# A change to a kernel

A Trainium2 kernel in raw Bass. Each change is traced through the code before it is run; then its result is given, and at the end why.

## The inputs

From the reference program:

~~~python
D_MODEL = 2048
BATCH = 1
SEQ = 256
DEPTH = 2
CHUNK = 64
N_MIXERS = 4
HEAD_DIM = 128
MIX_HEADS = D_MODEL // HEAD_DIM
DIFF_QK_DIM = HEAD_DIM // 2
Q_BLOCK = 128
N_BUCKETS = 32
BUCKET_MAX_DIST = 128
GMLP_WIDTH = D_MODEL
GMLP_BLOCK = 128
GMLP_GROUPS = MIX_HEADS
SWA_WINDOW = 128
SWA_WINDOW_CHUNKS = SWA_WINDOW // CHUNK
SWA_KV_HEADS = MIX_HEADS // 4
SSM_WIDTH = D_MODEL // 2
SSM_GROUP = 16
SSM_GROUPS = SSM_WIDTH // SSM_GROUP
SSM_STATE = 64
MEM_LEN = 256
MEM_HEADS = 4
MEM_WIDTH = MEM_HEADS * HEAD_DIM
FFN_HIDDEN = ((8 * D_MODEL // 3 + 255) // 256) * 256
A_PROJ = 2 * MIX_HEADS * 2 * DIFF_QK_DIM + MIX_HEADS * HEAD_DIM
A_OUT = MIX_HEADS * HEAD_DIM
B_PROJ = 2 * GMLP_WIDTH
B_OUT = GMLP_WIDTH
C_PROJ = (MIX_HEADS + 2 * SWA_KV_HEADS) * HEAD_DIM
C_OUT = MIX_HEADS * HEAD_DIM
D_PROJ = SSM_WIDTH
D_OUT = SSM_WIDTH
EPS = 1e-6
kernel_name = 'hybrid_chunk_causal_trunk'
~~~

The reference program's inputs, by name, type and shape:

~~~text
x: float32 [1, 256, 2048]
mem: float32 [1, 256, 2048]
rel_bias: float32 [32, 16]
norm_mix_g: float32 [2, 2048]
norm_mem_g: float32 [2, 2048]
norm_ffn_g: float32 [2, 2048]
mem_w_kv: float32 [2, 2048, 1024]
mem_q_norm_g: float32 [2, 128]
mem_k_norm_g: float32 [2, 128]
ffn_w_gate: float32 [2, 2048, 5632]
ffn_w_up: float32 [2, 2048, 5632]
ffn_w_down: float32 [2, 5632, 2048]
a_w_in: float32 [1, 2048, 6656]
a_w_out: float32 [1, 2560, 2048]
a_q_norm_g: float32 [1, 64]
a_k_norm_g: float32 [1, 64]
a_lambda_q1: float32 [1, 64]
a_lambda_k1: float32 [1, 64]
a_lambda_q2: float32 [1, 64]
a_lambda_k2: float32 [1, 64]
a_subln_g: float32 [1, 128]
b_w_in: float32 [1, 2048, 4608]
b_w_out: float32 [1, 2560, 2048]
b_ln_g: float32 [1, 2048]
b_ln_b: float32 [1, 2048]
b_w_s: float32 [1, 16, 128, 128]
b_b_s: float32 [1, 16, 128]
c_w_in: float32 [0, 2048, 3584]
c_w_out: float32 [0, 2560, 2048]
c_q_norm_g: float32 [0, 128]
c_k_norm_g: float32 [0, 128]
c_sinks: float32 [0, 16]
d_w_in: float32 [0, 2048, 1536]
d_w_out: float32 [0, 1536, 2048]
d_lambda_re: float32 [0, 64, 64]
d_lambda_im: float32 [0, 64, 64]
d_log_dt: float32 [0, 64]
d_B_re: float32 [0, 64, 64, 16]
d_B_im: float32 [0, 64, 64, 16]
d_C_re: float32 [0, 64, 16, 64]
d_C_im: float32 [0, 64, 16, 64]
d_D: float32 [0, 64, 16]
d_glu_w: float32 [0, 1024, 2048]
d_glu_b: float32 [0, 2048]
~~~

## The kernel

This version passes the check below. Parts that the changes do not touch are left out, as marked.

~~~python
# ... lines 1 to 3 stand in the diff
import concourse.bass as bass
from concourse import mybir
F32 = mybir.dt.float32
F32R = mybir.dt.float32r
ALU = mybir.AluOpType
ACT = mybir.ActivationFunctionType
AX = mybir.AxisListType
P = 128
D = 2048
SEQ = 256
TOK = SEQ // P
MEM = 256
BLOCK = 512
KT = D // P
# ... lines 18 to 21 left out
FFN = 5632
FT = FFN // P
OT = (D + MEM_HEADS * HD) // P
CHUNK_KT = 2
RING = 4
QT = D // BLOCK
HPB = BLOCK // HD
# ... lines 29 to 35 left out
IN_CHUNKS = KT // CHUNK_KT
OUT_CHUNKS = OT // CHUNK_KT
DOWN_CHUNKS = FT // CHUNK_KT
PAIRS = FFN // BLOCK
A_XQ = 3 * QT
B_XQ = 2 * QT
ROW_MEM, ROW_MIX, ROW_FFN = 0, 2 * KT, 4 * KT
# ... lines 43 to 62 left out
AHEAD = 3
HOOK = 4
CROSS_HOOK = 7
class Plan:
    def __init__(self, units, sevens=(), tail=0):
        self.units, self.sevens = units, sevens
        self.seq = [(u, g) for u in range(units - tail) for g in range(2)]
        self.seq += [(u, g) for g in range(2) for u in range(units - tail, units)]
        self.first = tuple(2 * u for u in sevens)
        self.second = tuple(2 * u + 1 for u in sevens)
        self.after = tuple(2 * u + 2 for u in sevens)
GATE_UP, GATE_UP_FIRST = Plan(IN_CHUNKS, (2, 4, 6)), Plan(IN_CHUNKS, (4, 6))
GATE_UP_LATE, GATE_UP_LAST = Plan(IN_CHUNKS, (2, 6)), Plan(IN_CHUNKS)
LATE = (FT - 4 * HPB) // HPB + 1
GATE_UP_PARTS = tuple(u // 2 for u in GATE_UP.sevens)
MIX_PLACE = {2: 2, 4: 0, 6: 1}
MIX_SPLIT = (4, 6, 2)
GATE_HOOK = 3
PAIR_CHUNKS = 2 * IN_CHUNKS
# ... lines 82 to 87 stand in the diff
DOWN_DONE_T = DOWN_DONE + 2
TURN_PAIRS = 2
APPLY = 2
PIECES = KT // CHUNK_KT
WARMING = (5, 5)
CATCH_UP = (6, 7)
CROSS_UNITS = [(2 * pair, t) for t in range(TOK) for pair in range(MEM_HEADS // 2)]
# ... lines 95 to 100 left out
def unit_steps(at, count, every, transpose_at, output_at):
    def unit(offset):
        n = (at - offset) // every
        return n if (at - offset) % every == 0 and 0 <= n < count else None
# ... lines 105 to 119 left out
def bucket_runs():
    b = t5_bucket(np.arange(REL - 1) - (2 * P - 1))
    runs, start = [], 0
    for r in range(1, REL):
        if r == REL - 1 or b[r] != b[start]:
            runs.append((int(b[start]), start, r))
            start = r
    return runs
class Tally:
    def __init__(self, per_turn):
        self.n = {k: 0 for k in per_turn}
        self.per_turn, self.turn = per_turn, None
    def add(self, name, by=1):
        self.n[name] += by
    def at(self, name, more=0):
        n = self.n[name] + more
        if self.turn is None or self.per_turn[name] == 0:
            return n
        return self.turn * self.per_turn[name] + n
    def enter(self, turn):
        self.turn, self.before = turn, dict(self.n)
    def leave(self, turns):
        for k, per in self.per_turn.items():
            assert self.n[k] - self.before[k] in (0, per), (k, self.n[k] - self.before[k])
            if self.n[k] == self.before[k]:
                continue
            self.n[k] += (turns - 1) * per
        self.turn = None
def trunk(nc, x, mem, rel_bias, norm_mix_g, norm_mem_g, norm_ffn_g, mem_w_kv, mem_q_norm_g,
# ... lines 149 to 152 left out
    with ctx:
        sem = lambda name: ctx.enter_context(nc.semaphore(name))
        sb = lambda name, shape, dt=F32: ctx.enter_context(nc.sbuf_tensor(name, shape, dt))
        x_res = sb("x_res", [P, TOK, D])
        raw = sb("raw", [P, RING, CHUNK_KT, BLOCK])
        w_hi = sb("w_hi", [P, RING, CHUNK_KT, BLOCK], F32R)
        w_lo = sb("w_lo", [P, RING, CHUNK_KT, BLOCK], F32R)
# ... lines 160 to 237 left out
        def buffers(pair):
            if pair >= LATE:
                return [gate_up_sums[0]] * len(GATE_UP_LATE.sevens)
            if pair == 0:
                return [gate_up_sums[1], gate_up_sums[0]]
            return [gate_up_sums[(pair + i) % 2] for i in range(len(GATE_UP.sevens))]
        def plan_of(pair):
            return GATE_UP_FIRST if pair == 0 else GATE_UP if pair < LATE else GATE_UP_LATE if pair < PAIRS - 1 else GATE_UP_LAST
# ... lines 246 to 260 left out
        raw_loaded = [sem(f"raw_loaded{s}") for s in range(RING)]
        hi_ready = sem("hi_ready")
        chunk_split = sem("chunk_split")
# ... lines 264 to 281 left out
        sums = sem("sums")
# ... lines 283 to 290 left out
        step = sem("step")
# ... lines 292 to 305 left out
        first_token_done = sem("first_token_done")
        weights_summed = sem("weights_summed")
        sums_hi = sem("sums_hi")
        sums_split = sem("sums_split")
        sums_used = sem("sums_used")
# ... lines 311 to 323 stand in the diff
        def ring_place(tally):
            n = tally.n["chunk"]
            ring_turn = n // RING
            if tally.turn is not None:
                ring_turn = tally.turn * (tally.per_turn["chunk"] // RING) + ring_turn
            return ring_turn, n % RING
# ... lines 330 to 336 left out
        def pair_banks(pair, first, last):
            sets = [(first, first + 1, O_BANKS, O_BANKS + 1), (last, last + 1, T_BANKS, T_BANKS + 1)]
            return sets[pair % 2], sets[1 - pair % 2]
# ... lines 340 to 343 left out
        def columns(j):
            return slice(j * BLOCK, (j + 1) * BLOCK)
        STREAM_GAIN = (ROW_FFN, ROW_MIX + KT, ROW_FFN + KT)
        ROOTS = [(TOK, N_MEM), (TOK * HPB, None), (TOK, N_MIX0), (TOK * HPB, None), (TOK * HPB, None)]
        for group in range(QT):
            if group >= 2:
                ROOTS.append((TOK * HPB, None))
            ROOTS += [(TOK * BLOCK // QK, None)] * 2
        ROOTS += [(TOK * HPB, None)] * 2
        ROOTS += [(TOK, N_FFN0), (TOK, N_MIX1), (TOK * HPB, None), (TOK, N_LN), (TOK, N_FFN1)]
        GIVEN = {norm: q + 1 for q, (_, norm) in enumerate(ROOTS) if norm is not None}
# ... lines 355 to 357 left out
        def layer_steps(layer, b, cross_step, diff_step):
            if b in ((2, 3), (3, 4))[layer]:
                return (lambda c: cross_step(IN_CHUNKS * (b - 2 - layer) + c)) if cross_step else None, CROSS_HOOK
            if layer == 0 and b >= 4:
                group, third = divmod(b - 4, 3)
                return (lambda c: diff_step(group, IN_CHUNKS * third + c)), DIFF_HOOKS[third]
# ... lines 364 to 368 left out
                return [("outputs", (b - 7) // 3)]
            return []
        SPARE_BLOCK = ("stream", 2)
        DOWN_LAST = ("stream", 2 * QT - 1)
        block = ctx.enter_context(nc.Block())
# ... lines 374 to 386 stand in the diff
                for c in chunks:
                    load(ktiles(w), c * CHUNK_KT, b * BLOCK)
            mem_t = mem[0].rearrange("(t p) n -> p t n", p=P)
            def load_memory(i):
                part = slice(i * CHUNK_KT * P, (i + 1) * CHUNK_KT * P)
                sp.dma_start(side[:, :, part], mem_t[:, :, part]).then_inc(mem_loaded[i], 16)
# ... lines 393 to 397 left out
            for row, count, source in ((ROW_MIX, 2 * KT, norm_mix_g.rearrange("l (k p) -> (l k) p", p=P)),
# ... lines 399 to 401 left out
                sp.dma_start(table[row:row + count, :], source).then_inc(table_loaded, 16)
            for i in range(2):
                part = slice(i * QK, (i + 1) * QK)
                sp.dma_start(table[ROW_AQ:ROW_AQ + 1, part], a_q_norm_g).then_inc(table_loaded, 16)
                sp.dma_start(table[ROW_AK:ROW_AK + 1, part], a_k_norm_g).then_inc(table_loaded, 16)
            for layer in range(2):
                for b in range(2):
                    load_block(mem_w_kv[layer], b, range(PIECES - 2 if (layer, b) == (0, 0) else 0, IN_CHUNKS))
            for layer, (w_in, w_out, blocks) in enumerate(((a_w_in, a_w_out, A_BLOCKS), (b_w_in, b_w_out, B_BLOCKS))):
                for _, _, b in blocks:
                    load_block(w_in[0], b, range(IN_CHUNKS))
                if layer == 0:
                    for b, c in TAIL_CHUNKS + END_CHUNKS:
# ... lines 415 to 426 stand in the diff
        @block.tensor
        def _(pe):
            tally = Tally(per_turn(TURN_PAIRS))
# ... lines 430 to 439 stand in the diff
                    pe.wait_ge(T_free, c + 1)
                steps = [(a, t) for a in range(CHUNK_KT) for t in range(TOK)]
                if token_first:
                    steps.sort(key=lambda at: at[1])
                for a, t in steps:
                    k = order[c] * CHUNK_KT + a
                    rows = slice(t * P, (t + 1) * P)
                    o = bank[outs[t]][:, :]
                    nc.tensor.matmul(o, hi[:, k, rows], w_hi[:, slot, a, :], start=(first and a == 0), stop=False)
                    nc.tensor.matmul(o, hi[:, k, rows], w_lo[:, slot, a, :], start=False, stop=False)
                    last = nc.tensor.matmul(o, lo[:, k, rows], w_hi[:, slot, a, :], start=False,
                                            stop=(last_one and a == CHUNK_KT - 1))
                    if token_first and (a, t) == (CHUNK_KT - 1, 0):
                        last.then_inc(first_token_done, 1)
                last.then_inc(chunk_used, 1)
                tally.add("chunk")
            def transpose4(tile, loaded=None):
                if loaded is not None:
# ... lines 458 to 472 left out
            def tile_of(tensor, j):
                return lambda t, a: tensor[:, t, j * BLOCK + a * P:j * BLOCK + (a + 1) * P]
# ... lines 475 to 484 left out
            def after(kind, j):
# ... lines 486 to 494 left out
                elif kind in ("mem_values", "values", "spatial"):
                    tally.add("evac")
                    pe.wait_ge(evacuated, tally.at("evac"))
                    if kind == "spatial" and j < 2:
                        spatial_weights(j)
            def mix(j):
                tally.add("evac")
                pe.wait_ge(evacuated, tally.at("evac"))
# ... lines 503 to 511 left out
            def run_block(previous, side_T, chunks, ready=(), steps=None, hook=HOOK, order=None, piece_ready=(), end=False):
                base = 2 * parity[0]
                parity[0] ^= 1
                for c in range(chunks):
                    if steps is not None:
                        steps(c)
                    for kind, j in previous:
                        if kind == "gated":
                            if c == hook:
                                mix(j)
                            elif c == hook + 2:
                                transpose4(y_tile)
                        elif c == hook:
                            after(kind, j)
                    product(side_T, (base, base + 1), c, order or range(chunks), c == 0, c == chunks - 1, ready,
                            piece_ready, token_first=(end and c == chunks - 1))
            def three(o, hi, lo, weight_hi, weight_lo, first, last_one):
                nc.tensor.matmul(o, hi, weight_hi, start=first, stop=False)
                nc.tensor.matmul(o, hi, weight_lo, start=False, stop=False)
                return nc.tensor.matmul(o, lo, weight_hi, start=False, stop=last_one)
# ... lines 532 to 538 stand in the diff
                      w_lo[:, slot, 1, :], first, last_one).then_inc(chunk_used, 1)
                tally.add("chunk")
# ... lines 541 to 547 stand in the diff
                      ).then_inc(chunk_used, 1)
                tally.add("chunk")
                pe.wait_ge(sums_split, tally.at("seven", 1))
                for i, o, (a_hi, a_lo), start in (
                        (0, sums[1], mixes[0], first), (3, adds[2], (hi[:, k, P:2 * P], lo[:, k, P:2 * P]), False),
                        (1, sums[3], mixes[2], first), (2, sums[2], mixes[1], first)):
                    if i == 1 and first:
                        pe.wait_ge(T_free, tally.at("t"))
                    last = three(bank[o][:, :], a_hi, a_lo, weights[0][:, i, :], weights[1][:, i, :], start, last_one and i < 3)
                last.then_inc(sums_used, 1)
                tally.add("seven")
            def run_pair(pair, plan, side_T, weights, banks, events, fresh=False, end=False):
                adds, sums = pair_banks(pair, *banks)
                wait(pe, y0_copied, tally.at("partial"))
                wait(pe, partial_made, tally.at("partial"))
                t_banks[0] = sums[2]
                for c, (u, g) in enumerate(plan.seq):
                    for event in events.get(c, ()):
                        after(*event)
                    if c in plan.first:
                        i = plan.first.index(c)
# ... lines 569 to 571 left out
                        seven_first(side_T, u, adds, sums, i == 0, i == len(plan.sevens) - 1)
                    elif c in plan.second:
                        i = plan.second.index(c)
                        seven_second(side_T, u, i % 2 if pair >= PAIRS else MIX_PLACE[u], weights[i], adds, sums, i == 0, i == len(plan.sevens) - 1)
                        if i == len(plan.sevens) - 1:
                            tally.add("partial")
                    else:
                        if plan is GATE_UP_FIRST and c == len(plan.seq) - 1:
# ... lines 580 to 586 stand in the diff
                u = FIRST_UNIT[f"cross {layer}"] + n
                wait(pe, T_free, tally.at("t"))
                wait(pe, exp_done, u)
                for i in range(2):
                    last = nc.tensor.matmul(bank[S_BANK][:, i * MEM:(i + 1) * MEM],
# ... lines 592 to 618 left out
            def cross_step(layer, at):
                s, tr, o = cross_steps(at)
                if o is not None:
                    cross_output(layer, o)
                if s is not None:
                    cross_scores(layer, s)
                if tr is not None:
# ... lines 626 to 719 left out
            for layer, blocks in enumerate((A_BLOCKS, B_BLOCKS)):
# ... lines 721 to 725 left out
                if layer == 0:
                    previous += [("outputs", QT - 2)]
                    bases = (2 * parity[0], 2 * (parity[0] ^ 1))
                    for i, (b, c) in enumerate(TAIL_CHUNKS):
# ... lines 730 to 733 left out
                        product(mixer_T, (bases[b], bases[b] + 1), c, OUT_ORDER, c == 0, False, (0, OUT_SPARE) if b == 0 else ())
# ... lines 735 to 738 left out
                    for i, (b, c) in enumerate(END_CHUNKS):
# ... lines 740 to 743 left out
                        product(mixer_T, (bases[b], bases[b] + 1), c, OUT_ORDER, c == 0, c == OUT_CHUNKS - 1,
# ... lines 745 to 750 left out
                for j in range(first, QT):
                    run_block(previous, mixer_T, OUT_CHUNKS, (0, OUT_EARLY) if j == 0 else (), order=OUT_ORDER)
                    previous = [("stream", j)]
                banks = (2 * parity[0], 2 * (parity[0] ^ 1))
                run_pair(0, plan_of(0), stream_T, buffers(0), banks, {HOOK: previous}, fresh=True)
                hidden = {GATE_HOOK: [("hidden", 0)]}
                with pe.Fori(0, (LATE - 2) // TURN_PAIRS) as turn:
                    tally.enter(turn)
                    for pair in (1, 2):
                        run_pair(pair, plan_of(pair), stream_T, buffers(pair), banks, hidden)
                    tally.leave((LATE - 2) // TURN_PAIRS)
                for pair in range(LATE - 1, PAIRS):
                    run_pair(pair, plan_of(pair), stream_T, buffers(pair), banks, hidden)
                run_pair(PAIRS, DOWN[0], hidden_T, down_sums[0], banks, hidden, fresh=True)
                if layer == 0:
                    events = {HOOK: [("stream", 0)], DOWN_NEXT: [("stream", 1)],
                              DOWN_DONE_T: [("collected", 0), ("stream", 2)]}
                else:
                    events = {DOWN_NEXT: [("final", 1)]}
                run_pair(PAIRS + 1, DOWN[1], hidden_T, down_sums[1], banks, events, fresh=True, end=(layer == 1))
                parity[0] ^= 1
                previous = [("stream", QT - 1)]
# ... lines 773 to 784 stand in the diff
                act.wait_ge(weights_summed, tally.at("seven", 1))
                nc.scalar.activation(weights[0], weights[2][:, :, :], ACT.Copy).then_inc(sums_hi, 1)
                tally.add("seven")
            def high_mix(place, made=1):
                act.wait_ge(mixes_made, tally.at("mix", made))
                tally.add("mix")
                hi, _, whole = mixes_at[place]
                nc.scalar.activation(hi, whole, ACT.Copy).then_inc(mixes_hi, 1)
            parity = [0]
            t_banks = [T_BANKS]
            def block_banks():
                base = 2 * parity[0]
                parity[0] ^= 1
                act.wait_ge(chunk_used, tally.at("chunk", -AHEAD - 1))
                return base
            def scrap_free():
                wait(act, transposed, tally.at("t"))
                wait(act, sums, tally.at("sums"))
            def norm_squares(base, norm):
                scrap_free()
                for t in range(TOK):
                    if norm is None:
                        last = nc.scalar.activation(y[:, t, :], bank[base + t][:, :], ACT.Square)
                    else:
                        last = nc.scalar.activation(y[:, t, :], bank[base + t][:, :], ACT.Square,
                                                    scale=factor(act, norm, t))
                last.then_inc(squares, 1)
            def high_part(dest, gain_row=None):
                act.wait_ge(transposed, tally.at("t", 1))
                for b in range(2):
                    if gain_row is None:
                        last = nc.scalar.activation(dest[:, 2 * b:2 * b + 2, :], half_T(t_banks[0], b), ACT.Copy)
                    else:
                        for a in (2 * b, 2 * b + 1):
                            last = nc.scalar.activation(dest[:, a, :], ktile(t_banks[0], a), ACT.Copy, scale=col(gain_row(a)))
                    last.then_inc(hi_T, 1)
                tally.add("t")
            def heads_T(dest, gain_row):
                act.wait_ge(transposed, tally.at("t", 1))
                for b in range(2):
                    last = nc.scalar.activation(dest[:, 2 * b:2 * b + 2, :], half_T(T_BANKS, b), ACT.Copy,
                                                scale=col(gain_row))
                last.then_inc(T_free, 1)
                tally.add("t")
            def stream_sums(source, j, ready, value):
                act.wait_ge(ready, value)
# ... lines 831 to 834 left out
                last.then_inc(sums, 1)
                tally.add("sums")
            NORM_OF = {"keys": N_MIX0, "queries": N_MIX0, "values": N_MIX0, "mem_keys": N_MEM, "mem_values": N_MEM}
            def stage1(kind, j, untransposed=0):
# ... lines 839 to 843 left out
                elif kind in ("mem_values", "values"):
                    base = block_banks()
                    for t in range(TOK):
                        dest = mem_v[:, j, t, :] if kind == "mem_values" else v_a[:, j % 2, t, :]
                        last = nc.scalar.activation(dest, bank[base + t][:, :], ACT.Copy,
                                                    scale=factor(act, NORM_OF[kind], t))
# ... lines 850 to 862 left out
            def stage2(kind, j, hidden=None):
# ... lines 864 to 885 left out
                elif kind == "spatial" and j < 2:
                    act.wait_ge(transposed, tally.at("t", 1))
                    for b in range(2):
                        first = 2 * HPB * j + HPB * b
                        last = nc.scalar.activation(ws_T[:, first:first + HPB, :],
                                                    bank[T_BANKS + b][:, :].rearrange("p (a q) -> p a q", a=HPB), ACT.Copy)
                    last.then_inc(T_free, 1)
                    tally.add("t")
            def run_block(previous, chunks, hidden=None, steps=None, hook=HOOK, ahead=AHEAD):
                for c in range(chunks):
                    if c < chunks + ahead - AHEAD:
                        splits(1)
# ... lines 898 to 900 left out
                    if steps is not None:
# ... lines 902 to 905 left out
            def take_pair(adds, layer, from_banks=False):
                if from_banks:
                    act.wait_ge(chunk_used, tally.at("chunk", -AHEAD - 1))
                scrap_free()
                for t in range(TOK):
# ... lines 911 to 914 left out
                    last = nc.scalar.activation(y[:, t, :], source, ACT.Silu, scale=factor(act, (N_FFN0, N_FFN1)[layer], t))
                last.then_inc(evacuated, 1)
            def run_pair(pair, plan, weights, banks, events, mixes=None, end=False, early=()):
                _, sums = pair_banks(pair, *banks)
                t_banks[0] = sums[2]
                for c in range(len(plan.seq)):
                    ahead = c + AHEAD
                    if c in early:
                        for event in events.get(c, ()):
                            event()
                    if ahead in plan.second:
# ... lines 926 to 932 stand in the diff
                    if mixes is not None and c in mixes:
                        i = mixes.index(c)
                        if pair < PAIRS:
                            high_mix(MIX_PLACE[MIX_SPLIT[i]], (2, 2, 1)[i])
                        else:
                            high_mix(i % 2)
                    if plan.sevens and c == plan.second[-1]:
                        act.wait_ge(chunk_used, tally.at("chunk", -RING))
                        nc.scalar.activation(partial[:, 0, :], bank[sums[0]][:, :], ACT.Copy).then_inc(y0_copied, 1)
                        tally.add("partial")
                t_banks[0] = T_BANKS
            def copy_T(u, width):
                act.wait_ge(at_done, u + 1)
                wait(act, o_done, u - 1)
                nc.scalar.activation(at_T[:, u % 2, 0:width], bank[AT_BANK][:, 0:width], ACT.Copy).then_inc(at_copied, 1)
            def cross_step(layer, at):
                s, tr, _ = cross_steps(at)
                if s is not None:
# ... lines 951 to 959 left out
                if tr is not None:
                    copy_T(FIRST_UNIT[f"cross {layer}"] + tr, HPB * P)
            def diff_step(group, at, steps_of=diff_steps):
                s, tr, _ = steps_of(at)
                if tr is not None:
                    copy_T(FIRST_UNIT["diff"] + group * GROUP_UNITS + tr, DIFF_WIDTH)
                if s is not None:
# ... lines 967 to 987 left out
            def memory_piece(i):
                act.wait_ge(transposed, tally.at("t", 1))
                for a in range(CHUNK_KT):
                    last = nc.scalar.activation(mem_T[0][0][:, i * CHUNK_KT + a, :], ktile(T_BANKS + i % 2, a), ACT.Copy,
                                                scale=col(ROW_MEM + i * CHUNK_KT + a))
# ... lines 993 to 1066 left out
            for layer, blocks in enumerate((A_BLOCKS, B_BLOCKS)):
# ... lines 1068 to 1093 left out
                run_pair(0, plan_of(0), buffers(0), banks, {0: [lambda: stage1(*previous[0])], HOOK: [lambda: stage2(*previous[0])]},
                         GATE_UP_HIGH)
                def hidden_events(hidden, adds=None):
                    return {0: [lambda: take_pair(adds, layer, adds is not None)],
                            GATE_HOOK: [lambda: stage2("hidden", layer, hidden)]}
                with act.Fori(0, (LATE - 2) // TURN_PAIRS) as turn:
                    tally.enter(turn)
                    for i in range(TURN_PAIRS):
                        first = turn * (TURN_PAIRS * HPB) + i * HPB
                        run_pair(1 + i, plan_of(1 + i), buffers(1 + i), banks, hidden_events(aT_hi[:, bass.ds(first, HPB), :]),
                                 early=(GATE_HOOK,))
                    tally.leave((LATE - 2) // TURN_PAIRS)
                for pair in range(LATE - 1, PAIRS):
                    run_pair(pair, plan_of(pair), buffers(pair), banks, hidden_events(aT_hi[:, (pair - 1) * HPB:pair * HPB, :]),
                             early=(GATE_HOOK,))
                mixes = [tuple(c - MIX_HIGH for c in plan.first) for plan in DOWN]
                run_pair(PAIRS, DOWN[0], down_sums[0], banks,
                         hidden_events(aT_hi[:, FT - HPB:FT, :], pair_banks(PAIRS - 1, *banks)[0]), mixes[0])
# ... lines 1112 to 1117 left out
                run_pair(PAIRS + 1, DOWN[1], down_sums[1], banks, events, mixes[1], end=(layer == 1))
# ... lines 1119 to 1125 left out
        def _(dve):
            tally = Tally(per_turn(TURN_PAIRS))
            def link(ins):
                ins.then_inc(step, 1)
                tally.add("step")
                dve.wait_ge(step, tally.at("step"))
# ... lines 1132 to 1137 stand in the diff
                    tally.add("chunk")
            last_buffer = [None]
            def sum_weights(weights):
                ring_turn, slot = ring_place(tally)
                b11, b21, b12, b22 = range(CHUNK_KT * slot, CHUNK_KT * slot + 4)
                total = weights[2]
                for s in (slot, slot + 1):
                    dve.wait_ge(raw_loaded[s], ring_turn * 16 + 16)
                wait(dve, sums_used, tally.at("seven", 0 if weights is last_buffer[0] else -1))
                last_buffer[0] = weights
                link(nc.vector.tensor_tensor(total[:, 0:2, :], raw_tiles[:, b22:b21:-1, :], raw_tiles[:, b21:b22 + 1:2, :],
                                             ALU.subtract))
                link(nc.vector.tensor_tensor(total[:, 2, :], raw_tiles[:, b12, :], total[:, 0, :], ALU.subtract))
                nc.vector.tensor_tensor(total[:, 3, :], raw_tiles[:, b11, :], total[:, 2, :], ALU.subtract
                                        ).then_inc(weights_summed, 1)
            def low_sums(weights):
                hi, lo, total = weights
                dve.wait_ge(sums_hi, tally.at("seven", 1))
                nc.vector.tensor_tensor(lo, total[:, :, :], hi.bitcast(F32), ALU.subtract).then_inc(sums_split, 1)
                tally.add("seven")
            def mix_hidden(i, u):
                place, part = i % 2, slice(u * CHUNK_KT, (u + 1) * CHUNK_KT)
                mixes = mix_raw[:, place, :, :]
                wait(dve, sums_used, tally.at("seven", -1 if i else 0))
                whole = partial[:, 2 * TOK - 1, :].rearrange("p (a q) -> p a q", a=CHUNK_KT)
                link(nc.vector.tensor_tensor(whole, aT_hi[:, part, :].bitcast(F32), aT_lo[:, part, :].bitcast(F32), ALU.add))
                (a11, a21), (a12, a22) = ((whole[:, a, 0:P], whole[:, a, P:2 * P]) for a in range(CHUNK_KT))
# ... lines 1165 to 1175 left out
            def block_banks(ahead=AHEAD + 1, spare=False):
                dve.wait_ge(chunk_used, tally.at("chunk", -ahead))
# ... lines 1178 to 1189 left out
            def norm_sums(groups):
                tally.add("sq")
                dve.wait_ge(squares, tally.at("sq"))
                wait(dve, pow_given, tally.n["pow"])
# ... lines 1194 to 1228 left out
            def low_part(dest, high, gain_row=None, place=None):
                high = high.bitcast(F32)
                for b in range(2):
                    tally.add("split_t")
                    dve.wait_ge(hi_T, tally.at("split_t"))
# ... lines 1234 to 1245 left out
            def norm_of_stream():
                tally.add("sums", QT)
                dve.wait_ge(sums, tally.at("sums"))
                wait(dve, pow_given, tally.n["pow"])
# ... lines 1250 to 1252 left out
            NORM_OF = {"keys": N_MIX0, "queries": N_MIX0, "mem_keys": N_MEM, "outputs": None}
# ... lines 1254 to 1259 left out
            def stage1a(kind, j, ahead=AHEAD + 1):
# ... lines 1261 to 1272 left out
                elif kind == "stream":
                    if (kind, j) == DOWN_LAST:
                        dve.wait_ge(chunk_used, tally.at("chunk", -AHEAD - 1))
                        outs = down_adds[0][1::2]
                    else:
                        base = block_banks(ahead, (kind, j) == SPARE_BLOCK)
                        outs = (base, base + 1)
                    add_stream(j % QT, outs).then_inc(y_ready, 1)
                elif kind == "spatial":
                    block_banks()
                    tally.add("evac")
                    dve.wait_ge(evacuated, tally.at("evac"))
# ... lines 1285 to 1300 left out
            def gated(j):
                tally.add("evac")
                dve.wait_ge(evacuated, tally.at("evac"))
# ... lines 1304 to 1346 left out
            def times_gate(layer, ups):
                tally.add("evac")
                dve.wait_ge(evacuated, tally.at("evac"))
# ... lines 1350 to 1353 left out
            def take_pair(adds, layer):
                dve.wait_ge(chunk_used, tally.at("chunk", -AHEAD - 1))
# ... lines 1356 to 1363 left out
            def collect(sums, half=None):
                tally.add("partial")
                dve.wait_ge(y0_copied, tally.at("partial"))
                dve.wait_ge(sums_used, tally.at("seven"))
                y1, y2, y3 = (bank[sums[i]][:, :] for i in (1, 2, 3))
# ... lines 1369 to 1372 left out
                if half is not None:
# ... lines 1374 to 1379 left out
            def run_pair(pair, plan, weights, banks, events, mixes=None, half=None, end=False, early=()):
                sums = pair_banks(pair, *banks)[1]
                t_banks[0] = sums[2]
                for c in range(len(plan.seq)):
                    ahead = c + AHEAD
                    if ahead in plan.first:
                        i = plan.first.index(ahead)
                        if i == 0 and 0 < pair < PAIRS:
                            dve.wait_ge(weights_summed, tally.at("seven", 1))
                            last_buffer[0] = weights[i]
                        else:
                            sum_weights(weights[i])
                    if ahead in plan.after:
                        low_sums(weights[plan.after.index(ahead)])
# ... lines 1394 to 1400 stand in the diff
                            event()
                    if half is not None and c + MIX_MAKE in plan.first:
                        i = plan.first.index(c + MIX_MAKE)
                        mix_hidden(i, plan.sevens[i])
                    if mixes is not None and c in mixes:
                        i = mixes.index(c)
                        low_mix(i % 2 if pair >= PAIRS else MIX_PLACE[MIX_SPLIT[i]])
                    if plan.sevens and c == plan.after[-1]:
                        collect(sums, half)
                t_banks[0] = T_BANKS
            def run_block(previous, chunks, hidden=None, steps=None, hook=HOOK, early=None, ahead=AHEAD):
                for c in range(chunks):
                    if early is not None:
                        early(c)
                    if c < chunks + ahead - AHEAD:
                        splits(1)
                    if steps is not None:
                        steps(c)
                    for kind, j in previous:
# ... lines 1420 to 1423 left out
                        if kind == "gated":
                            if c == hook:
                                gated(j)
                            elif c == hook + 2:
                                stage2(kind, j)
                        elif c == hook:
                            stage2(kind, j, hidden)
            def cross_step(layer, at):
                s, _, _ = cross_steps(at)
                if s is not None:
# ... lines 1434 to 1475 left out
            def memory_part(j):
                hi, lo = mem_T[1]
                for b in range(2):
                    tally.add("split_t")
                    dve.wait_ge(hi_T, tally.at("split_t"))
# ... lines 1481 to 1484 left out
            def memory_piece(i):
                tally.add("split_t")
                dve.wait_ge(hi_T, tally.at("split_t"))
# ... lines 1488 to 1536 left out
            pairs = lam_in[:, :, :].rearrange("p (a b) s -> p a b s", b=2)
            link(nc.vector.tensor_tensor(pairs[:, :, 0, :], pairs[:, :, 0, :], pairs[:, :, 1, :], ALU.mult))
            nc.vector.tensor_reduce(lam[:, 0:2], pairs[:, :, 0, :], AX.X, ALU.add).then_inc(lam_sums, 1)
# ... lines 1540 to 1543 left out
            for layer, blocks in enumerate((A_BLOCKS, B_BLOCKS)):
# ... lines 1545 to 1578 left out
                def take_last():
                    adds = pair_banks(PAIRS - 1, *banks)[0]
                    dve.wait_ge(chunk_used, tally.at("chunk", -AHEAD - 1))
                    times_gate(layer, [bank[adds[2 * t + 1]][:, :] for t in range(TOK)])
                with dve.Fori(0, (LATE - 2) // TURN_PAIRS) as turn:
                    tally.enter(turn)
                    for i in range(TURN_PAIRS):
                        first = turn * (TURN_PAIRS * HPB) + i * HPB
                        run_pair(1 + i, plan_of(1 + i), buffers(1 + i), banks, hidden_events(1 + i, bass.ds(first, HPB)),
                                 early=(GATE_HOOK,))
                    tally.leave((LATE - 2) // TURN_PAIRS)
                for pair in range(LATE - 1, PAIRS):
                    run_pair(pair, plan_of(pair), buffers(pair), banks, hidden_events(pair, slice((pair - 1) * HPB, pair * HPB)),
                             early=(GATE_HOOK,))
                mixes = [tuple(c - MIX_LOW for c in plan.first) for plan in DOWN]
                events = hidden_events(PAIRS, slice(FT - HPB, FT))
                events[0] = [take_last]
                run_pair(PAIRS, DOWN[0], down_sums[0], banks, events, mixes[0], half=0)
                first_adds = pair_banks(PAIRS, *banks)[0]
                down_adds[0] = pair_banks(PAIRS + 1, *banks)[0]
                ready = y_ready if layer == 0 else x_final
                def take_first():
                    dve.wait_ge(chunk_used, tally.at("chunk", -AHEAD - 1))
                    for j in range(2):
                        last = add_stream(j, first_adds[j::2])
                    last.then_inc(ready, 2)
                def take_third():
                    dve.wait_ge(chunk_used, tally.at("chunk", -AHEAD - 1))
                    add_stream(2, down_adds[0][0::2]).then_inc(ready, 1)
# ... lines 1608 to 1611 left out
                run_pair(PAIRS + 1, DOWN[1], down_sums[1], banks, events, mixes[1], half=1, end=(layer == 1))
                parity[0] ^= 1
                previous = [DOWN_LAST]
            for t in range(TOK):
                if t == 0:
                    dve.wait_ge(first_token_done, 1)
                else:
                    dve.wait_ge(chunk_used, tally.at("chunk"))
                x = x_res[:, t, columns(QT - 1)]
# ... lines 1621 to 1627 stand in the diff
                pool.wait_ge(pool_step, tally.at("step"))
            def sum_weights(weights, used):
                ring_turn, slot = ring_place(tally)
                b11, b21, b12, b22 = range(CHUNK_KT * slot, CHUNK_KT * slot + 4)
                total = weights[2]
                for s in (slot, slot + 1):
                    pool.wait_ge(raw_loaded[s], ring_turn * 16 + 16)
                wait(pool, sums_used, used)
                link(nc.gpsimd.tensor_tensor(total[:, 0:2, :], raw_tiles[:, b22:b21:-1, :], raw_tiles[:, b21:b22 + 1:2, :],
                                             ALU.subtract))
                link(nc.gpsimd.tensor_tensor(total[:, 2, :], raw_tiles[:, b12, :], total[:, 0, :], ALU.subtract))
                nc.gpsimd.tensor_tensor(total[:, 3, :], raw_tiles[:, b11, :], total[:, 2, :], ALU.subtract
# ... lines 1640 to 1647 stand in the diff
            link(nc.gpsimd.memset(ident[:, :], 0.0))
            nc.gpsimd.affine_select(out=ident[:, :], in_=ident[:, :], compare_op=ALU.not_equal, fill=1.0, base=0,
                                    pattern=[[-1, P]], channel_multiplier=1).then_inc(consts, 1)
            pool.wait_ge(biasT_loaded, 16)
            for bucket, first, end in bucket_runs():
                last = nc.gpsimd.tensor_copy(rel_row[:, REL - 1 - end:REL - 1 - first], biasT[:, bucket:bucket + 1].to_broadcast([HEADS, end - first]))
            last.then_inc(rel_made, 1)
            for q, (count, norm) in enumerate(ROOTS):
                pool.wait_ge(pow_asked, q + 1)
                dest = pow_out[:, q % 2, 0:count] if norm is None else rstd[:, norm, :]
                nc.gpsimd.tensor_tensor(dest, pow_in[:, q % 2, 0:count], halves[:, 0:count], ALU.pow
                                        ).then_inc(pow_given, 1)
                if norm in (N_FFN0, N_FFN1):
                    layer = (N_FFN0, N_FFN1).index(norm)
                    blocks = 4 + sum(len(b) for b in (A_BLOCKS, B_BLOCKS)[:layer + 1])
                    tally.n["chunk"] = (IN_CHUNKS * blocks + QT * OUT_CHUNKS * (layer + 1) + PAIR_CHUNKS
# ... lines 1664 to 1675 stand in the diff
        "a_k_norm_g", "a_lambda_q1", "a_lambda_k1", "a_lambda_q2", "a_lambda_k2", "a_subln_g",
        "b_w_in", "b_w_out", "b_ln_g", "b_ln_b", "b_w_s", "b_b_s"]
def kernel(**inputs):
    import numpy as _np
    import concourse.bacc as _bacc
    from concourse import mybir as _mybir
    from concourse.bass_utils import run_bass_kernel_spmd as _run
    nc = _bacc.Bacc("TRN2", target_bir_lowering=False, num_devices=1, dynamic_dma_scratch_size=1024)
    arrays, args = {}, []
    for name in _INS:
        a = _np.ascontiguousarray(inputs[name])
        arrays[f"in_{name}_dram"] = a
        args.append(nc.dram_tensor(f"in_{name}_dram", a.shape, _mybir.dt.from_np(a.dtype), kind="ExternalInput").ap())
    args.append(nc.dram_tensor("out_0_dram", (1, SEQ, D), _mybir.dt.float32, kind="ExternalOutput").ap())
# ... lines 1690 to 1692 left out
~~~

## The check

Each version is built for the chip and then run in the instruction-level simulator with its race detector on. The run must end, and the outputs must be finite and agree with the reference within bounds. A version can fail by a data race, a semaphore race, a deadlock, NaN or inf, wrong values, a read of memory that it has not written, or a refusal by the build. The simulator fills memory that was never written with NaN and refuses most reads of bytes that still belong to an earlier tile.

## Change 1, to the kernel above

~~~diff
--- before.py
+++ after.py
@@ -1,3 +1,4 @@
+import collections
 import math
 from contextlib import ExitStack
 import numpy as np
@@ -82,6 +83,7 @@
 TAIL_UNITS = 4
 DOWN = (Plan(DOWN_CHUNKS, (4, 6, 9, 11, 14, 16, 19)), Plan(DOWN_CHUNKS, (5, 7, 10, 12, 15, 17), TAIL_UNITS))
 MIX_MAKE, MIX_HIGH, MIX_LOW = 6, 5, 4
+ADDED = (3, 6, 7, 10, 11)
 GATE_UP_HIGH, GATE_UP_LOW = (1, 6, 8), (2, 7, 9)
 DOWN_NEXT = 7
 DOWN_DONE = 2 * DOWN_CHUNKS - TAIL_UNITS
@@ -311,13 +313,17 @@
         memory_kept = sem("memory_kept")
         memory_split = sem("memory_split")
         mixes_made = sem("mixes_made")
+        negated = sem("negated")
+        low_added = [sem(f"low_added{s}") for s in range(RING)]
         mixes_hi = sem("mixes_hi")
         mixes_split = sem("mixes_split")
         y0_copied = sem("y0_copied")
         partial_made = sem("partial_made")
         gate_summed = sem("gate_summed")
         def per_turn(pairs):
-            return dict(chunk=PAIR_CHUNKS * pairs, t=pairs, y=pairs, split_t=2 * pairs, evac=pairs, sq=0, sums=0, pow=0,
+            by_slot = {f"added{s}": pairs * sum(c % RING == s for c in ADDED) for s in range(RING)}
+            return dict(by_slot, split=(PAIR_CHUNKS - len(ADDED)) * pairs, negated=len(ADDED) * pairs,
+                        chunk=PAIR_CHUNKS * pairs, t=pairs, y=pairs, split_t=2 * pairs, evac=pairs, sq=0, sums=0, pow=0,
                         step=(2 * len(GATE_UP.sevens) + 1) * pairs, seven=len(GATE_UP.sevens) * pairs, partial=pairs,
                         gate=TOK * pairs, mix=0)
         assert PAIR_CHUNKS % RING == 0
@@ -374,13 +380,19 @@
         @block.sync
         def _(sp):
             tally = Tally(per_turn(1))
-            def load(w, k0, first_col):
+            kinds = collections.deque([False] * RING, RING)
+            def load(w, k0, first_col, added=False):
                 ring_turn, slot = ring_place(tally)
                 if tally.turn is not None or ring_turn > 0:
-                    sp.wait_ge(chunk_split, tally.at("chunk", 1 - RING))
+                    if kinds[0]:
+                        sp.wait_ge(low_added[slot], tally.at(f"added{slot}") * 16)
+                    else:
+                        sp.wait_ge(chunk_split, tally.at("split", -sum(not kind for kind in list(kinds)[1:])))
                 sp.dma_start(raw[:, slot], w[:, k0:k0 + CHUNK_KT, bass.ds(first_col, BLOCK)]
                              ).then_inc(raw_loaded[slot], 16)
                 tally.add("chunk")
+                tally.add(f"added{slot}" if added else "split")
+                kinds.append(added)
             def ktiles(w):
                 return w.rearrange("(k p) n -> p k n", p=P)
             def load_block(w, b, chunks):
@@ -415,12 +427,15 @@
                         load_block(w_out[0], b, [OUT_ORDER[c]])
                 for b in range(3 if layer == 0 else 0, QT):
                     load_block(w_out[0], b, OUT_ORDER)
-                with sp.Fori(0, PAIRS) as pair:
+                for c in range(IN_CHUNKS):
+                    for w in (ffn_w_gate, ffn_w_up):
+                        load(ktiles(w[layer]), c * CHUNK_KT, 0)
+                with sp.Fori(0, PAIRS - 1) as pair:
                     tally.enter(pair)
                     for c in range(IN_CHUNKS):
-                        for w in (ffn_w_gate, ffn_w_up):
-                            load(ktiles(w[layer]), c * CHUNK_KT, pair * BLOCK)
-                    tally.leave(PAIRS)
+                        for g, w in enumerate((ffn_w_gate, ffn_w_up)):
+                            load(ktiles(w[layer]), c * CHUNK_KT, pair * BLOCK + BLOCK, 2 * c + g in ADDED)
+                    tally.leave(PAIRS - 1)
                 for half, plan in enumerate(DOWN):
                     for u, g in plan.seq:
                         load_block(ffn_w_down[layer], 2 * half + g, [u])
@@ -430,10 +445,17 @@
             parity = [0]
             t_banks = [T_BANKS]
             asked = dict(cross_scores=0, diff_scores=0, transposed=0)
-            def product(side_T, outs, c, order, first, last_one, ready=(), piece_ready=(), token_first=False):
+            def weights_ready(slot, added=False):
+                if added:
+                    pe.wait_ge(low_added[slot], tally.at(f"added{slot}", 1) * 16)
+                    tally.add(f"added{slot}")
+                else:
+                    pe.wait_ge(chunk_split, tally.at("split", 1))
+                    tally.add("split")
+            def product(side_T, outs, c, order, first, last_one, ready=(), piece_ready=(), token_first=False, added=False):
                 hi, lo = side_T
                 _, slot = ring_place(tally)
-                pe.wait_ge(chunk_split, tally.at("chunk", 1))
+                weights_ready(slot, added)
                 if c in ready:
                     pe.wait_ge(T_free, tally.at("t"))
                 if c in piece_ready:
@@ -532,7 +554,7 @@
             def seven_first(side_T, u, adds, sums, first, last_one):
                 hi, lo = side_T
                 _, slot = ring_place(tally)
-                pe.wait_ge(chunk_split, tally.at("chunk", 1))
+                weights_ready(slot)
                 k = u * CHUNK_KT
                 three(bank[adds[0]][:, :], hi[:, k, 0:P], lo[:, k, 0:P], w_hi[:, slot, 0, :], w_lo[:, slot, 0, :], False, False)
                 three(bank[sums[0]][:, :], hi[:, k + 1, 0:P], lo[:, k + 1, 0:P], w_hi[:, slot, 1, :],
@@ -541,7 +563,7 @@
             def seven_second(side_T, u, place, weights, adds, sums, first, last_one):
                 hi, lo = side_T
                 _, slot = ring_place(tally)
-                pe.wait_ge(chunk_split, tally.at("chunk", 1))
+                weights_ready(slot)
                 k = u * CHUNK_KT
                 mixes = [(mixes_at[place][0][:, i, :], mixes_at[place][1][:, i, :]) for i in range(4)]
                 three(bank[adds[1]][:, :], *mixes[3], w_hi[:, slot, 0, :], w_lo[:, slot, 0, :], False, False
@@ -580,7 +602,7 @@
                             tally.add("mix")
                             pe.wait_ge(mixes_split, tally.at("mix"))
                         product(side_T, (adds[g], adds[2 + g]), u, range(plan.units), u == 0, u == plan.units - 1,
-                                token_first=(end and c == len(plan.seq) - 1))
+                                token_first=(end and c == len(plan.seq) - 1), added=(0 < pair < PAIRS and c in ADDED))
                 t_banks[0] = T_BANKS
             def cross_scores(layer, n):
                 h0, t = CROSS_UNITS[n]
@@ -773,12 +795,14 @@
         @block.scalar
         def _(act):
             tally = Tally(per_turn(TURN_PAIRS))
-            def splits(count, tiles=CHUNK_KT):
+            def splits(count, tiles=CHUNK_KT, added=False):
                 for _ in range(count):
                     ring_turn, slot = ring_place(tally)
                     act.wait_ge(raw_loaded[slot], ring_turn * 16 + 16)
                     if tally.turn is not None or ring_turn > 0:
                         act.wait_ge(chunk_used, tally.at("chunk", 1 - RING))
+                    if added:
+                        nc.scalar.activation(w_lo[:, slot], raw[:, slot], ACT.Copy, scale=-1.0).then_inc(negated, 1)
                     nc.scalar.activation(w_hi[:, slot, 0:tiles], raw[:, slot, 0:tiles], ACT.Copy).then_inc(hi_ready, 1)
                     tally.add("chunk")
             def high_sums(weights):
@@ -926,7 +950,7 @@
                         splits(1, 1)
                         high_sums(weights[plan.second.index(ahead)])
                     elif not end or ahead < len(plan.seq):
-                        splits(1)
+                        splits(1, added=(0 < pair < PAIRS and ahead in ADDED))
                     if c not in early:
                         for event in events.get(c, ()):
                             event()
@@ -1132,6 +1156,7 @@
             def splits(count, tiles=CHUNK_KT):
                 for _ in range(count):
                     _, slot = ring_place(tally)
+                    tally.add("split")
                     dve.wait_ge(hi_ready, tally.at("chunk", 1))
                     nc.vector.tensor_tensor(w_lo[:, slot, 0:tiles], raw[:, slot, 0:tiles], w_hi[:, slot, 0:tiles].bitcast(F32),
                                             ALU.subtract).then_inc(chunk_split, 1)
@@ -1394,7 +1419,9 @@
                     if c in early:
                         for event in events.get(c, ()):
                             event()
-                    if not end or ahead < len(plan.seq):
+                    if 0 < pair < PAIRS and ahead in ADDED:
+                        tally.add("chunk")
+                    elif not end or ahead < len(plan.seq):
                         splits(1, 1 if ahead in plan.second else CHUNK_KT)
                     if c not in early:
                         for event in events.get(c, ()):
@@ -1621,7 +1648,8 @@
                 nc.vector.tensor_tensor(x, bank[down_adds[0][2 * t + 1]][:, :], x, ALU.add).then_inc(x_final, 1)
         @block.gpsimd
         def _(pool):
-            tally = Tally(dict(step=2 * TURN_PAIRS, chunk=PAIR_CHUNKS * TURN_PAIRS, seven=len(GATE_UP.sevens) * TURN_PAIRS))
+            tally = Tally(dict(step=2 * TURN_PAIRS, chunk=PAIR_CHUNKS * TURN_PAIRS, seven=len(GATE_UP.sevens) * TURN_PAIRS,
+                               negated=len(ADDED) * TURN_PAIRS))
             def link(ins):
                 ins.then_inc(pool_step, 1)
                 tally.add("step")
@@ -1640,8 +1668,16 @@
                                         ).then_inc(weights_summed, 1)
             def sum_pair(pair):
                 start = tally.n["chunk"]
-                tally.n["chunk"] = start + plan_of(pair).first[0]
-                sum_weights(buffers(pair)[0], tally.at("seven", 0 if buffers(pair)[0] is buffers(pair - 1)[-1] else -1))
+                if plan_of(pair).sevens:
+                    tally.n["chunk"] = start + plan_of(pair).first[0]
+                if plan_of(pair).sevens:
+                    sum_weights(buffers(pair)[0], tally.at("seven", 0 if buffers(pair)[0] is buffers(pair - 1)[-1] else -1))
+                for c in ADDED:
+                    slot = c % RING
+                    tally.add("negated")
+                    pool.wait_ge(negated, tally.at("negated"))
+                    nc.gpsimd.dma_start(w_lo[:, slot].bitcast(F32), raw[:, slot], accum_op=ALU.add
+                                        ).then_inc(low_added[slot], 16)
                 tally.n["chunk"] = start + PAIR_CHUNKS
                 tally.add("seven", len(plan_of(pair).sevens))
             nc.gpsimd.memset(halves[:, :], -0.5)
@@ -1664,12 +1700,7 @@
                                         + layer * (PAIRS * PAIR_CHUNKS + QT * DOWN_CHUNKS))
                     per_layer = sum(len(plan_of(p).sevens) for p in range(PAIRS)) + sum(len(p.sevens) for p in DOWN)
                     tally.n["seven"] = layer * per_layer + len(GATE_UP_FIRST.sevens)
-                    with pool.Fori(0, (LATE - 2) // TURN_PAIRS) as turn:
-                        tally.enter(turn)
-                        for pair in (1, 2):
-                            sum_pair(pair)
-                        tally.leave((LATE - 2) // TURN_PAIRS)
-                    for pair in range(LATE - 1, PAIRS - 1):
+                    for pair in range(1, PAIRS):
                         sum_pair(pair)
 _INS = ["x", "mem", "rel_bias", "norm_mix_g", "norm_mem_g", "norm_ffn_g", "mem_w_kv", "mem_q_norm_g",
         "mem_k_norm_g", "ffn_w_gate", "ffn_w_up", "ffn_w_down", "a_w_in", "a_w_out", "a_q_norm_g",
~~~

### Trace

1. The diff, hunk by hunk.
 - `import collections`; `ADDED = (3, 6, 7, 10, 11)`.
 - New semaphores `negated` and `low_added[0..3]`; `per_turn` gains `added0..3`, `split`, `negated`.
 - SP: `load` waits on `low_added[slot]` or `chunk_split`, depending on what the chunk four back was. The pair loop is peeled: pair 0 is static, then `Fori(0, PAIRS - 1)`.
 - PE: `weights_ready` replaces the `chunk_split` wait in `product`, `seven_first` and `seven_second`; `added=` is passed from `run_pair`.
 - ACT: for an added chunk, `w_lo[:, slot]` is written with scale -1.0 from `raw`, then `w_hi` is written.
 - DVE: `splits` counts `split`; added chunks only advance `chunk`.
 - Pool: the tally gains `negated`; `sum_pair` issues accumulating DMAs `raw` -> `w_lo`; the Fori is replaced by a static `range(1, PAIRS)`.

2. Constants. KT = 16, IN_CHUNKS = 8, PAIR_CHUNKS = 16, PAIRS = 11, FT = 44, LATE = 28 // 4 + 1 = 8. Fori in PE, ACT and DVE: 3 turns of 2 pairs (1..6), then static 7..10. ADDED slots: 3->3, 6->2, 7->3, 10->2, 11->3. So added2 = 2, added3 = 3, split = 11 per pair. Firsts are 4, 8, 12 and seconds 5, 9, 13; late plans have 4, 12 and 5, 13. No ADDED member is a seven chunk, so no half-width split collides with it.

3. Does `Tally.leave` still hold? PE adds per two pairs split 22, added2 4, added3 6, matching `per_turn(2)`. DVE adds split 22 and chunk 32. ACT adds none of the new keys, and a difference of 0 is allowed. SP uses `per_turn(1)`: split 11, added2 2, added3 3. Every assertion holds.

4. Do the SP wait values hold? At loop entry `kinds` covers chunks 12..15 of pair 0, all False; in the steady state chunks 12..15 are also False, so the once-traced body fits each turn. Load 7: `kinds[0]` is chunk 3, True; in layer 0 it waits `low_added[3] >= (3*turn + 1) * 16`, the right count. Load 8: `kinds` holds chunks 4, 5, 6, 7, of which 5 is the only False in the last three, so it waits for splits through chunk 4. Correct.

5. Pool counts. `negated` rises by 5 per pair, 50 per layer, and ACT produces exactly the same 50, in the same order. With no turn entered, `at` returns n. Pair 10 has no sevens, so `sum_weights` is skipped as before and only the DMAs are issued. Static step counts continue from n.

6. Does Pool's order deadlock? Before chunk 3's DMA it waits for `raw_loaded` of chunks 4 and 5, whose loads need the splits of chunks 0 and 1, and for `sums_used` of the preceding pair. None needs chunk 3's low part. Chunk 7's load needs DMA 3, already issued by then. No cycle appears.

7. Is the arithmetic sound? `w_lo` is F32R, so the copy with -1.0 stores the negative of the rounded value, and adding fp32 `raw` leaves raw minus its high part. Both DMA sides are F32, so there is no cast; accumulation from GpSimd is what the Trainium skill, on DMA, requires. Whether the build objects to an fp32 DMA result feeding an F32R matmul is not shown by any printed line; the Trainium skill does not say.

8. Two DMAs on one `low_added[3]`: DMA 7 needs `negated` for 7, hence raw 7, hence load 7, which waits for DMA 3's full count. Only one is in flight, so the count is clean.

9. Is the `w_lo` write in ACT free of old readers? It comes after `act.wait_ge(chunk_used, tally.at("chunk", 1 - RING))`, so chunk n-4 has been used. The DVE's next write to the slot follows hi_ready, which follows another such wait. Closed.

10. Who orders `w_hi` for an added chunk? ACT issues
 `activation(w_lo[:, slot], raw[:, slot], ..., scale=-1.0).then_inc(negated, 1)` and then
 `activation(w_hi[:, slot, 0:tiles], raw...).then_inc(hi_ready, 1)`.
 Pool waits only on `negated`, which fires when the first of the two completes. PE waits only on `low_added[slot]`. The old `chunk_split` wait carried hi_ready through the DVE; for added chunks the DVE now does only `tally.add("chunk")`. Does another path cover it?

11. Chunk 3, pair 1. ACT splits it at c = 0, before event 0 `take_pair`. That leads through `evacuated`, the DVE's `times_gate` and the transposition at PE's GATE_HOOK = 3, ahead of product 3. This path plausibly orders PE's read for chunk 3.

12. Chunk 6, pair 1. ACT reaches it at c = 3, after the early `stage2`. PE before product 6 waits for split 4 (hi 4), split 5 (hi 5) and `sums_split` of the first seven, whose `sums_hi` ACT gave at ahead = 5, before hi 6. Then `low_added[2]`, which follows only negate 6. No pair-1 event lies at c = 4..6 and no mixes are passed. Nothing orders ACT's write of `w_hi[:, 2]` before PE's matmul reads. The DMA's roughly 2 µs merely makes the bad order unlikely.

13. The raw buffer has the same hole. Load 7 waits for `low_added[3]` and overwrites `raw[:, 3]`; the high activation of chunk 3 still reads `raw[:, 3]` after `negated` fired. SP's earlier waits cover splits 0..2 only, all before hi 3 on ACT. Load 10 against hi 6 on slot 2 is alike: load 9 waits for split 5, load 8 for split 4. The ACT read and the SP write have no ordering. The Trainium skill's overview calls engines independent processors with only semaphores between them, so ACT's program order after `negated` gives PE and SP nothing.

14. Middle and last trips: pairs 7..10 repeat the pattern statically; chunks 10 and 11 follow it. Later DVE waits on hi_ready for chunk 8 come too late for product 6 or load 7.

15. Weighing. Counts, slots and queues agree, and the values would normally come out right by timing. The unclosed orders in steps 12 and 13 exist on every schedule and are first met in pair 1 of layer 0. A race detector should report `raw` or `w_hi`. A build objection over F32R remains a smaller possibility.

Verdict before the run: it fails with a data race (chance of passing: 14 in 100).

### Result

The version failed with a data race.

~~~text
RaceCondition: Single-core race (core 0)
WRITE(raw) without proper synchronization with prior op READ(raw) which is Activation instruction #490, but this WRITE is only synchronized with Activation instructions through #489. The current op is SDMA packets on HWDGE queue of SP (qSPDynamicHW) engines 0,1,2,3,4,5,6,7,8,9,10,11,12,13,14,15 (#217 on engine 0).
Prior Instruction I-12819 : ACT Activation out=[dt.float32r@w_hi_set+3072:[[4096, 128], [1, 1024]]] in=[dt.float32@raw_set+3072:[[4096, 128], [1, 1024]], 0, 1, 0] func=ActivationFunctionType.Copy  update:S[hi_ready]++1
Current Instruction I-510 :  SP DMACopy wait:S[low_added3]>=R[SP_tmp_507] out=[dt.float32@raw_set+3072:[[4096, 128], [512, 2], [1, 512]], R64[SP_bcreg0_lo:SP_bcreg0_hi]] in=[dt.float32@in_ffn_w_up_dram_set:R[SP_tmp_500][[5632, 128], [720896, 2], [1, 512]], R64[SP_bcreg0_lo:SP_bcreg0_hi]] queue=qSPDynamicHW mode=Copy oob_is_err=True cce_op=AluOpType.bypass single_packet=False ant_dge_precooked=True  update:S[raw_loaded3]+=16
~~~

## Trying a fix

Steps 10 and 13 found this: Activation #490, the `w_hi` copy of `raw`, follows #489, which raises `negated`; SP's reload, waiting on `low_added3`, is covered only through #489. Raising `negated` from the later activation repairs this and step 12's `w_hi` read.

~~~diff
--- before.py
+++ after.py
@@ -802,7 +802,7 @@
                     if tally.turn is not None or ring_turn > 0:
                         act.wait_ge(chunk_used, tally.at("chunk", 1 - RING))
+                    nc.scalar.activation(w_hi[:, slot, 0:tiles], raw[:, slot, 0:tiles], ACT.Copy).then_inc(hi_ready, 1)
                     if added:
                         nc.scalar.activation(w_lo[:, slot], raw[:, slot], ACT.Copy, scale=-1.0).then_inc(negated, 1)
-                    nc.scalar.activation(w_hi[:, slot, 0:tiles], raw[:, slot, 0:tiles], ACT.Copy).then_inc(hi_ready, 1)
                     tally.add("chunk")
             def high_sums(weights):
~~~

The increment of `negated` now covers both activations, and Pool's wait, the accumulating DMA and `low_added` carry that order to PE and SP. No count changes, and ACT gains no wait, so no new deadlock arises. Both `w_lo` and `w_hi` still follow the `chunk_used` wait. What remains is a fault the early stop hid: the rounding of the DMA result in an F32R buffer, or an order in a later pair. That risk is moderate. Chance of passing: 77 in 100.

The patched version passed the check.

The run confirms that the swap removes the reported race and that the check finds no other fault; the patched version was not run on a chip. It cures both orders, `raw` before its reload and `w_hi` before the matmul. It gives up starting an added chunk's accumulating DMA while its high copy still runs. Waits on `hi_ready` in `load` and `weights_ready` would be another place to mend.

## Why change 1 failed

The semaphore increment of a compute instruction covers that instruction and the engine's earlier compute instructions, not a later one. The rule comes from the message and from the Trainium skill's big-picture page: engines run independently, and unsynchronised access to the same memory is a hazard. Before the change, DVE awaited `hi_ready` before it raised `chunk_split`, which both SP and PE awaited. The same orders are open on a chip, where wrong values could follow, though DMA latency may usually hide them; this was not run on one.

The trace in hindsight. The verdict before the run was right: steps 10 and 13 decided it. The read of `w_hi` in step 12 was not reported; the patched version orders it by the same swap, so no run tested that order alone. The pass settles step 7's doubt about the build and the values as far as the check goes, and it supports the counts of steps 3 to 5 and the absence of deadlock in step 6. Step 11's "plausibly orders" rested partly on left-out lines of the transposition path and was rightly given no weight in the verdict.

To carry over. When a new path bypasses an engine whose semaphore carried an earlier wait onward, list every read and write that the old wait covered. If one engine issues two instructions, an increment on the first does not cover the second's accesses.
